# A change to a kernel

A Trainium2 kernel in Tile. Each change is traced through the code before it is run; then its result is given, and at the end why.

## The inputs

From the reference program:

~~~python
D_MODEL = 1024
BATCH = 1
SEQ = 1024
DEPTH = 2
HEAD_DIM = 64
A_Q_HEADS = 4
A_KV_HEADS = 2
A_RADIUS = 128
B_WIDTH = 256
SHORT_CONV = 3
C_HEADS = 4
C_Q_RANK = 256
C_KV_RANK = 128
C_NOPE_DIM = 64
C_ROPE_DIM = 32
C_V_DIM = 64
C_Q_BLOCK = 128
ROPE_THETA = 10000.0
D_HEADS = 4
D_PATTERNS = ((128, 1), (512, 4), (2048, 16))
REL_BUCKETS = 32
REL_MAX_DISTANCE = 1024
N_BIAS_HEADS = A_Q_HEADS + D_HEADS * len(D_PATTERNS)
MIX_WIDTH = A_Q_HEADS * HEAD_DIM + B_WIDTH + C_HEADS * C_V_DIM + D_HEADS * HEAD_DIM
IN_SPLITS = (A_Q_HEADS * HEAD_DIM, A_KV_HEADS * HEAD_DIM, A_KV_HEADS * HEAD_DIM,
             B_WIDTH, B_WIDTH, B_WIDTH,
             C_Q_RANK, C_KV_RANK, C_ROPE_DIM) + (D_HEADS * HEAD_DIM,) * (3 * len(D_PATTERNS))
IN_WIDTH = sum(IN_SPLITS)
D_FF = ((8 * D_MODEL // 3 + 127) // 128) * 128
FFN_CONV = 3
EPS = 1e-6
NEG = -1e30
kernel_name = 'hybrid_parallel_mixer_encoder'
_drawn_inputs = setup_inputs
def setup_inputs(seed: int = 0) -> dict:
    key = jax.random.key(seed)
    ks = jax.random.split(key, 18)
    f32 = jnp.float32
    def nrm(k, shape, scale):
        return jax.random.normal(k, shape, f32) * scale
    L = DEPTH
    return {
        'x': nrm(ks[0], (BATCH, SEQ, D_MODEL), 1.0),
        'c': nrm(ks[1], (BATCH, D_MODEL), 1.0),
        'positions': jnp.tile(jnp.arange(SEQ, dtype=jnp.int32)[None, :], (BATCH, 1)),
        'rel_bias': nrm(ks[2], (REL_BUCKETS, N_BIAS_HEADS), 0.5),
        'w_mod': nrm(ks[3], (L, D_MODEL, 6 * D_MODEL), 0.5 * D_MODEL ** -0.5),
        'b_mod': nrm(ks[4], (L, 6 * D_MODEL), 0.01),
        'norm_g': 1.0 + nrm(ks[5], (L, 4, D_MODEL), 0.1),
        'w_in': nrm(ks[6], (L, D_MODEL, IN_WIDTH), D_MODEL ** -0.5),
        'a_sink': nrm(ks[7], (L, A_Q_HEADS), 0.5),
        'b_conv': nrm(ks[8], (L, SHORT_CONV, B_WIDTH), SHORT_CONV ** -0.5),
        'c_norm_q': 1.0 + nrm(ks[9], (L, C_Q_RANK), 0.1),
        'c_norm_kv': 1.0 + nrm(ks[10], (L, C_KV_RANK), 0.1),
        'c_w_uq': nrm(ks[11], (L, C_Q_RANK, C_HEADS * (C_NOPE_DIM + C_ROPE_DIM)), C_Q_RANK ** -0.5),
        'c_w_ukv': nrm(ks[12], (L, C_KV_RANK, C_HEADS * (C_NOPE_DIM + C_V_DIM)), C_KV_RANK ** -0.5),
        'w_out': nrm(ks[13], (L, MIX_WIDTH, D_MODEL), MIX_WIDTH ** -0.5),
        'w_up': nrm(ks[14], (L, D_MODEL, 2 * D_FF), D_MODEL ** -0.5),
        'ffn_conv': nrm(ks[15], (L, FFN_CONV, 2 * D_FF), FFN_CONV ** -0.5),
        'w_down': nrm(ks[16], (L, D_FF, D_MODEL), D_FF ** -0.5),
    }
def setup_inputs(seed=0):
    import zlib
    import numpy as np
    out = dict(_drawn_inputs(seed))
    spreads = {}
    factors = {'a_sink': 200.0, 'c_norm_q': 8.0, 'c_norm_kv': 4.906, 'rel_bias': 4.291}
    for name, (base, spread) in spreads.items():
        noise = np.random.default_rng([zlib.crc32(name.encode()), seed]).standard_normal(out[name].shape)
        drawn = base * np.exp(spread * noise) if base else spread * noise
        out[name] = __import__('jax').numpy.asarray(drawn.astype(out[name].dtype))
    for name, factor in factors.items():
        out[name] = (out[name] * factor).astype(out[name].dtype)
    return out
~~~

## The kernel

This version passes the check below. Parts that the changes do not touch are left out, as marked.

~~~python
import math
from contextlib import ExitStack
from itertools import cycle
import numpy as np
import concourse.bass as bass
import concourse.tile as tile
from concourse import mybir
F32 = mybir.dt.float32
F32R = mybir.dt.float32r
I32 = mybir.dt.int32
AF = mybir.ActivationFunctionType
ALU = mybir.AluOpType
AX = mybir.AxisListType
PSUM = bass.MemoryType.PSUM
DRAM = bass.MemoryType.DRAM
DEPTH = 2
D = 1024
S = 1024
KT = 8
DFF = 2816
FT = DFF // 128
# ... lines 22 to 30 left out
PW = _o
# ... lines 32 to 49 left out
HALVES = (slice(0, 512), slice(512, 1024))
# ... lines 51 to 62 left out
    for off, ln, zero, st, rad, step in zip(OH_OFF, OH_LEN, OH_ZERO, OH_STRIDE, OH_RADIUS, OH_STEP):
# ... lines 64 to 67 left out
class Trunk:
    def __init__(self, ctx, tc, a):
        self.ctx, self.tc, self.nc, self.a = ctx, tc, tc.nc, a
        self.last = self.be = None
    def pool(self, name, bufs=1, **kw):
        return self.ctx.enter_context(self.tc.tile_pool(name=name, bufs=bufs, **kw))
    def tmp(self, tag):
        return self.t4.tile([128, 1026], F32, name=f"t{tag}", tag=f"t{tag}")[:, :1024]
# ... lines 76 to 80 left out
    def weight(self, src, n=1024, pool=None, tags=("wh", "wl"), eng=None, to=None):
        nc = self.nc
        raw = self.raw.tile([128, 1024], F32, name="raw", tag="raw")
# ... lines 84 to 129 left out
        for eng, acc in accs.items():
# ... lines 131 to 149 left out
    def temps(self, pool=None, tag="", x=None, more=False):
        if pool:
            bufs = {"acc": 1, "sq": 2, "t": 2 if x == "few" else 3, "x": 2}
            if more:
                bufs = {"acc": 3, "sq": 8, "t": 3, "x": 4}
            return lambda kind: pool.tile([128, 1024 if kind == "x" else 512], F32, name=kind, tag=kind + tag,
                                          bufs=bufs[kind])
        tags = {"acc": cycle("a"), "sq": cycle("bc"), "t": cycle("nbc")}
        def get(kind):
            if kind == "x":
                return x() if x else self.raw.tile([128, 1024], F32, name="raw", tag="raw")
            return self.tmp(next(tags[kind]))[:, :512]
        return get
    def setup(self):
        nc, a = self.nc, self.a
        c = self.const
        self.par = c.tile([128, PW], F32, name="par")
# ... lines 167 to 176 left out
    def open_u(self, name):
        self.uctx = ExitStack()
        self.ub = self.uctx.enter_context(self.tc.tile_pool(name=name, bufs=1, reuse_waits="tile", side="right"))
    def open_end(self):
        self.be = self.pool("be", reuse_waits="tile", side="right")
        return self.be
    def open_h(self, name):
        self.hctx = ExitStack()
        p = self.hctx.enter_context(self.tc.tile_pool(name=name, bufs=1, reuse_waits="tile", side="right"))
# ... lines 186 to 188 left out
    def open_shared(self, name):
        self.hctx = ExitStack()
        p = self.hctx.enter_context(self.tc.tile_pool(name=name, bufs=1, reuse_waits="tile", side="right"))
# ... lines 192 to 198 left out
        def mixed():
# ... lines 200 to 202 left out
        self.mixed = mixed
        return qlc, kls, rt, sc
    def tables(self):
        nc, a, tc = self.nc, self.a, self.tc
        with tc.tile_pool(name="tab", bufs=1, reuse_waits="tile") as p:
# ... lines 208 to 223 left out
    def rotary(self):
        nc, a, tc = self.nc, self.a, self.tc
        with tc.tile_pool(name="rot", bufs=1, reuse_waits="tile") as p:
# ... lines 227 to 238 left out
            def nearest(dst, src, scale):
                nc.vector.tensor_scalar(dst, src, scale, magic, op0=ALU.mult, op1=ALU.add)
                nc.vector.tensor_scalar(dst, dst, magic, None, op0=ALU.subtract)
            def fma(dst, x, s, y):
                nc.vector.scalar_tensor_tensor(dst, x, s, y, op0=ALU.mult, op1=ALU.add)
# ... lines 244 to 264 left out
            nc.vector.tensor_scalar(t, hi, -1.0, None, op0=ALU.mult)
            nc.vector.tensor_tensor(t, t, hi, op=ALU.max)
            nc.vector.tensor_scalar(t, t, -1.0, math.pi / 2, op0=ALU.mult, op1=ALU.add)
# ... lines 268 to 271 left out
            nc.vector.tensor_scalar(tbl[:, :, 32:48], tbl[:, :, 48:64], -1.0, None, op0=ALU.mult)
            nc.vector.tensor_copy(self.csk[:, :, 0:16], tbl[:, :, 0:16])
            nc.vector.tensor_copy(self.csk[:, :, 16:32], tbl[:, :, 48:64])
            for i in range(2):
                ps = self.psc.tile([128, 512], F32, name="pm", tag="psc")
                for j in range(4):
                    nc.tensor.transpose(ps[0:64, 128 * j:128 * j + 128], tbl[:, 4 * i + j, :], self.ident)
# ... lines 279 to 285 stand in the diff
            acc = room[u] if room else self.mc.tile([128, 512], F32, name="mc", tag="mc")
            for k in range(KT):
# ... lines 288 to 307 stand in the diff
        acc = mc.tile([128, n], F32, name="mc", tag="mc")
        row = mc.tile([1, 512 - n], F32, name="row", tag="row")
        ps = self.pj.tile([128, 512], F32, name="pj", tag="pj")[0:1, :512 - n]
        for k in range(KT):
            w = mr.tile([128, 512], F32, name="mr", tag="mr")
            at = 1024 * j + 512 * c
            nc.sync.dma_start(w, self.a["w_mod"][l, 128 * k:128 * k + 128, at:at + 512])
            s = self.cact[:, k:k + 1]
            if k == 0:
                nc.vector.tensor_scalar(acc, w[:, :n], s, None, op0=ALU.mult)
            else:
                nc.vector.scalar_tensor_tensor(acc, w[:, :n], s, acc, op0=ALU.mult, op1=ALU.add)
            nc.tensor.matmul(ps, s, w[:, n:], start=k == 0, stop=k == KT - 1)
        nc.scalar.activation(row, ps, AF.Copy)
        return l, j, [acc, row], 4 * c
    def mod_end(self, part):
        nc = self.nc
        l, j, accs, at = part
        ps = self.psc.tile([128, 512], F32, name="pm", tag="psc")
        blocks = [acc[:, at:at + 128] for acc in accs for at in range(0, acc.shape[1], 128)]
        for t, block in enumerate(blocks):
            nc.tensor.matmul(ps[:, t:t + 1], block, self.ones[0:block.shape[0], 0:1], start=True, stop=True)
        self.mod_put(l, j, at, len(blocks), ps)
    def mod_fold(self, part, t):
        nc = self.nc
        l, j, accs, _ = part
        r, s, m = (self.small() for _ in range(3))
        for u, acc in enumerate(accs):
            nc.vector.transpose(t, acc)
            nc.vector.tensor_reduce(r[:, 16 * u:16 * u + 16], t.rearrange("p (f i) -> p f i", i=32), axis=AX.X,
                                    op=ALU.add)
        nc.vector.tensor_copy(s[0:64], r[64:128])
        nc.vector.tensor_add(r[0:64], r[0:64], s[0:64])
        nc.vector.tensor_copy(s[0:32], r[32:64])
        nc.vector.tensor_add(r[0:32], r[0:32], s[0:32])
        for b in range(4):
            nc.vector.tensor_copy(m[32 * b:32 * b + 32, 0:8], r[0:32].rearrange("p (t b) -> p b t", b=4)[:, b])
        self.mod_put(l, j, 0, 8, m)
    def mod_put(self, l, j, at, n, m):
        nc = self.nc
        o = l * 48 + j * 8 + at
        nc.vector.tensor_add(self.mod[:, o:o + n], m[:, 0:n], self.par[:, _P["bmod"] + o:_P["bmod"] + o + n])
        g = {1: 0, 2: 1, 4: 2, 5: 3}.get(j)
        if g is not None:
            g = l * 32 + g * 8 + at
# ... lines 353 to 375 left out
    def dense_input(self, y, l, half, temp, adders):
# ... lines 377 to 389 left out
        self.t2, self.t3, self.t4w = [], [], []
        for i in range(4):
            j = 4 + i
            a, b, t12 = y[i], y[j], temp("x")
            t1, t2, t3, t4 = t12[:, n1], t12[:, n2], temp("sq"), temp("t")
# ... lines 395 to 403 left out
            for to, k, t, eng in ((self.t2, i, t2, None), (self.t4w, None, t4, nc.vector), (self.t3, j, t3, None)):
                room = self.te.tile([128, 1024], F32R, name="t4", tag=f"t4{i}") if k is None else self.new_y(k, F32R)
                self.split(room[:, n1], room[:, n2], t, eng)
                to.append((room[:, n1], room[:, n2]))
    def residual(self, y, l, g, hs, xsrc, dst, temp, adders=None, rs=None):
        nc, w = self.nc, hs.stop - hs.start
        rs = rs or self.rstd([t[:, hs] for t in y], D, temp, adders)
        for k in range(KT):
            yk = y[k][:, hs]
            if k % 2 == 0:
                xs = temp("x")[:, :2 * w]
# ... lines 415 to 422 left out
        nc.tensor.matmul(ps, wh, xh, start=first, stop=False, skip_group_check=True)
        nc.tensor.matmul(ps, wh, xl, start=False, stop=False, skip_group_check=True)
        return nc.tensor.matmul(ps, wl, xh, start=False, stop=last, skip_group_check=True)
# ... lines 426 to 438 left out
            ps = self.pj.tile([128, 512], F32, name="pj", tag="pj")
# ... lines 440 to 446 left out
        ks = [self.kp.tile([128, S], F32R, name="ks", tag="ks") for _ in range(2)]
        for half, ps in self.project(l, name, i):
# ... lines 449 to 462 left out
        for half, ps in self.project(l, name, i):
# ... lines 464 to 473 left out
    def new_v(self, tag, heads, pool=None, ones=True):
# ... lines 475 to 479 left out
        def taken(tt, h):
            at = 65 * (heads * tt + h)
            return v[:, at:at + 96]
        def put(t0, t1):
            return v[:, 65 * heads * t0:65 * heads * t1].rearrange("p (t h c) -> p t h c", h=heads, c=65)[..., 0:64]
        taken.tile = v
# ... lines 486 to 491 left out
        for half, ps in self.project(l, "av", 0):
# ... lines 493 to 500 left out
    def values(self, l, p):
# ... lines 502 to 507 left out
        room = [self.sp.tile([128, 1024], F32R, name=t, tag=t) for t in ("s20", "s21")]
        ws = [self.weight(src[:, k * w:min(k + n, KT) * w], min(n, KT - k) * w, to=room if k == n else None)
# ... lines 510 to 544 left out
    def scores(self, ps, ks, kt, q, q0, q1, first=True):
# ... lines 546 to 550 left out
        self.last = nc.tensor.matmul(ps, ks[:, c], ql[:, q0:q1], start=False, stop=True, skip_group_check=True)
    def weigh(self, o, v, h, pieces, s, n, scale=1.0, seen=None):
        nc = self.nc
        seen = set() if seen is None else seen
        for at in range(0, n, 512):
            w = min(512, n - at)
            nc.scalar.activation(s[:, at:at + w], s[:, at:at + w], AF.Exp, scale=scale)
            for tt, off, cs, co in pieces:
                if at <= off < at + w:
                    nc.tensor.matmul(o[0:96, co], v(tt, h), s[:, cs], start=co.start // 512 not in seen, stop=False,
                                     skip_group_check=True)
# ... lines 562 to 577 left out
        self.mark = nc.vector.tensor_mul(out(dst), nat(src), out(t[b:b + 64, :q]))
# ... lines 579 to 590 left out
    def half_a(self, l, h, half, ks, q, v, bias, o, es):
        nc = self.nc
        base = 512 * half
        s = self.sp.tile([128, 2048], F32, name="s", tag=next(self.turn))
        pieces, cover = [], {0: [], 1: [], 2: []}
# ... lines 596 to 601 left out
            ps = self.psc.tile([128, 512], F32, name="psc", tag="psc")
# ... lines 603 to 608 left out
        for slot, c in cover.items():
            at = 0
            for x0, x1 in sorted(c) + [(512, 512)]:
                if x0 > at:
                    nc.vector.memset(s[:, 512 * slot + at:512 * slot + x0], NEG)
                at = x1
# ... lines 615 to 636 left out
        ks = self.heads_k(l, "ak", 0, between=lambda: next(va))
# ... lines 638 to 649 left out
    def scores_d(self, p, h, ks, q):
# ... lines 651 to 653 left out
        pieces = []
        def put(off, ps, n, bc0, reps=1):
# ... lines 656 to 668 left out
                ps = self.psc.tile([128, 512], F32, name="psc", tag="psc")
# ... lines 670 to 676 left out
        elif p == 1:
            for kt in range(2):
                for i in range(0, 4, 2):
                    ps = self.psc.tile([128, 512], F32, name="psc", tag="psc")
                    for u in range(2):
# ... lines 682 to 684 left out
                        at, c0 = 1024 * kt + 256 * r, 512 * (r % 2) + r // 2
                        pieces.append((2 * r + kt, at, slice(at, at + 256), slice(c0, c0 + 511, 2)))
                    put(1024 * kt + 256 * i, ps, 512, 128 - 128 * kt, 2)
        else:
            for i in range(0, 8, 4):
                ps = self.psc.tile([128, 512], F32, name="psc", tag="psc")
                for u in range(4):
# ... lines 692 to 694 left out
                    pieces.append((j, 128 * j, slice(128 * j, 128 * j + 128), slice(c0, c0 + 509, 4)))
                put(128 * i, ps, 512, 0, 4)
        return s, pieces
    def attend_d(self, h, units, vs):
# ... lines 699 to 701 left out
        slots = [(r, s[:, at:at + 1024]) for r, (s, _) in zip(DILATION, units) for at in range(0, s.shape[1], 1024)]
# ... lines 703 to 717 left out
        for p, (s, pieces) in enumerate(units):
            self.weigh(o, vs[p], h, pieces, s, s.shape[1], seen=seen)
        den = self.denominators(o, 1024, nat, v3)
        self.store_mix(768 + 64 * h, self.normalise(None, o[0:64], 1024, 0, den, nat, v3))
    def modulations(self):
# ... lines 723 to 729 stand in the diff
        def pattern(p, i):
            ks = self.heads_k(l, f"dk{p}", i, DILATION[p])
            qs = self.heads_q(l, f"dq{p}", i, DILATION[p])
            return [self.scores_d(p, 2 * i + j, ks[j], qs[j]) for j in range(2)]
        vs, units = [], []
        for p in range(3):
            next(fill, None)
# ... lines 737 to 739 left out
        next(fill, None)
# ... lines 741 to 745 left out
    def product_b(self, l, i, t, o, halves=(0, 1)):
# ... lines 747 to 749 left out
        for half, ps in self.project(l, "bc", i, halves):
            nc.scalar.activation(t[:, 1 + 512 * half:513 + 512 * half], ps, AF.Copy)
        for half, ps in self.project(l, "bh", i, halves):
            hs = slice(1 + 512 * half, 513 + 512 * half)
            if i == 0:
                nc.scalar.activation(o[:, hs], ps, AF.Copy)
# ... lines 756 to 758 left out
    def finish_b(self, l, i, t, o):
        nc = self.nc
        o = o[:, :1024]
        self.conv3(o, t, lambda t: self.par[:, _P["bconv"] + l * 6 + t * 2 + i:_P["bconv"] + l * 6 + t * 2 + i + 1])
        for half, ps in self.project(l, "bb", i):
            hs = HALVES[half]
            if l == i == 0:
                nc.scalar.activation(t[:, hs], ps, AF.Copy)
                nc.gpsimd.tensor_mul(o[:, hs], o[:, hs], t[:, hs])
# ... lines 768 to 777 stand in the diff
        nc = self.nc
        out = {}
        for name, n, g in (("ckv", 1, _P["cnkv"] + l), ("cq", 2, _P["cnq"] + 2 * l)):
            hi = [self.lp.tile([128, S], F32R, name=f"{name}h{i}") for i in range(n)]
            lo = [self.lp.tile([128, S], F32R, name=f"{name}l{i}") for i in range(n)]
            raw = [(self.qp.tile([128, S], F32, name="raw", tag="qh") if n == 1 else
                    (self.lp if i else self.kp).tile([128, S], F32, name="raw", tag="ks")) for i in range(n)]
            for i in range(n):
                for half, ps in self.project(l, name, i):
                    nc.scalar.activation(raw[i][:, 512 * half:512 * half + 512], ps, AF.Copy)
            tags = {"acc": cycle("a"), "sq": cycle("b"), "t": cycle("n")}
            rs = self.rstd(raw, 128 * n, lambda kind: self.tmp(next(tags[kind])))
            for i in range(n):
                nc.vector.scalar_tensor_tensor(raw[i], raw[i], self.par[:, g + i:g + i + 1], rs,
                                               op0=ALU.mult, op1=ALU.mult)
                self.split(hi[i], lo[i], raw[i])
# ... lines 794 to 808 left out
    def key_rows(self, kt):
        nc = self.nc
        krh, krl = (self.lp.tile([128, S], F32R, name=n) for n in ("krh", "krl"))
        for i in range(2):
            ps = self.psc.tile([128, 512], F32, name="pm", tag="psc")
            for j in range(4):
                nc.tensor.transpose(ps[0:64, 128 * j:128 * j + 128], kt[:, 4 * i + j, :], self.ident)
            hs = slice(512 * i, 512 * i + 512)
            nc.scalar.activation(krh[64:128, hs], ps[0:64, :], AF.Copy)
# ... lines 818 to 826 left out
            ps = self.pj.tile([128, 512], F32, name="pj", tag="pj")
# ... lines 828 to 832 left out
    def group_c(self, l, lat, kr, v, wuk, wuq):
# ... lines 834 to 858 left out
                ps = self.pj.tile([128, 512], F32, name="pj", tag="pj")
# ... lines 860 to 866 left out
        ks, qs = keys(0), queries(0)
        end = lambda o, dst=None: self.normalise(dst, o[0:64], 1024, 64 if dst is not None else 0,
                                                 self.denominators(o, 1024))
        last = None
        for h in range(4):
# ... lines 872 to 881 left out
            last = o
# ... lines 883 to 888 left out
    def attend_c(self, l, h, quarter, kh, kl, qh, ql, v, o):
# ... lines 890 to 893 left out
        pieces = []
        for i in range(4):
            pool, tag = (self.pj, "pj") if i > 1 and h == 3 else (self.psc, "psc")
            ps = pool.tile([128, 512], F32, name="psc", tag=tag)
            for u in range(2):
                kt = 2 * i + u
                ts = slice(128 * kt, 128 * kt + 128)
                with self.behind():
                    self.last = self.mm3(ps[:, 256 * u:256 * u + 256], kh[:, ts], kl[:, ts], qh[:, qs],
                                         ql[:, qs], u == 0, True)
                pieces.append((kt, 256 * kt, slice(256 * kt, 256 * kt + 256), qs))
            nc.scalar.activation(s[:, 512 * i:512 * i + 512], ps, AF.Copy)
# ... lines 906 to 913 left out
        for eng, c0, c1 in ((nc.vector, 0, 4), (nc.gpsimd, 7, 8), (nc.vector, 4, 7)):
            s3 = s[:, 256 * c0:256 * c1].rearrange("p (s q) -> p s q", q=256)
            eng.tensor_sub(s3, s3, m.unsqueeze(1).broadcast_to([128, c1 - c0, 256]))
        self.weigh(o, v, h, pieces, s, 2048, 96.0 ** -0.5)
    def mixer(self, l):
        tc, nc = self.tc, self.nc
        with ExitStack() as e:
            def p(n, b, ctx=e, **kw):
                return ctx.enter_context(tc.tile_pool(name=f"{n}{l}", bufs=b, reuse_waits="tile", **kw))
            self.cp = p("cp", 1)
            self.vp, self.kp, self.qp = p("vp", 1), p("kp", 3), p("qp", 2)
            with ExitStack() as e2:
                self.qlp, self.bp, self.sp = p("qlp", 1, e2), p("bp", 1, e2), p("sp", 1, e2)
                self.vst = p("vst", 2, e2)
                self.ql = [self.qlp.tile([128, S], F32R, name=f"ql{h}") for h in range(2)]
                for h in range(2):
                    nc.gpsimd.memset(self.ql[h][64 - 64 * h:128 - 64 * h].bitcast(F32), 0.0)
                self.turn = cycle(("s00", "s01", "s10"))
# ... lines 932 to 935 left out
            tb, ob = (self.kp.tile([128, 1026], F32, name="u", tag="ks") for _ in range(2))
# ... lines 937 to 941 left out
            self.cs = self.lp.tile([128, S], F32, name="cs")
            nc.vector.memset(self.cs[0:64, :], 1.0)
            nc.sync.dma_start(self.cs[64:128, :], self.csd)
            self.finish_b(l, 1, tb, ob)
            kr = self.key_rows(self.key_rope())
# ... lines 947 to 952 stand in the diff
            self.group_c(l, lat, kr, v, wuk, wuq)
    def project_out(self, l, y, between):
        nc = self.nc
        order = ORDER_MIX
        with self.tc.tile_pool(name=f"wo{l}", bufs=1, reuse_waits="tile") as wo:
            def load(m, eng=None):
                at = (None, ("wh", "wl")) if m < 2 else (self.fw, ("uh", "ul")) if m < 5 else (wo, (f"oh{m}", f"ol{m}"))
                return self.weight(self.a["w_out"][l, m], 1024, *at, eng=eng)
            ws = [load(m) for m in range(2)]
# ... lines 962 to 964 left out
            for half in range(2):
                hs = HALVES[half]
# ... lines 967 to 969 left out
            ws += [load(m, nc.vector) for m in range(2, 4)]
            def products(half, ms, pools, turns):
                hs = HALVES[half]
                ps = [pool.tile([128, 512], F32, name="pw", tag=tag) for pool, tag in pools]
                for i, k in sorted(((i, k) for i in range(len(ms)) for k in order),
                                   key=lambda t: order.index(t[1]) if turns else t[0]):
                    w, ks = ws[ms[i]], slice(128 * k, 128 * k + 128)
                    self.mm3(ps[i], w[0][:, ks], w[1][:, ks], self.hh[k][:, hs], self.hl[k][:, hs],
                             k == order[0], k == order[-1])
                    if k == order[-1]:
                        nc.scalar.activation(y[ms[i]][:, hs], ps[i], AF.Copy)
            pj, psc = (self.pj, "pj"), (self.psc, "psc")
            products(0, range(4), (pj, pj, psc, psc), True)
            ws += [load(m) for m in range(4, 8)]
            for m in range(4, 8):
                products(0, (m,), (pj,), False)
            between[0]()
            for m in (2, 3, 4, 5, 0, 1, 6, 7):
                products(1, (m,), (pj,), False)
                if m == 0:
                    between[1]()
    def pair(self, dt=F32R):
        pool, tags = ((self.fw, ("uh", "ul")), (self.w, ("wh", "wl")))[next(self.turn)]
# ... lines 993 to 998 left out
    def up_weight(self, l, t):
        return self.weight(self.a["w_up"][l, t], to=self.pair())
    def quarter(self, ps, w, at, xs, first=True, last=True, order=None):
        nc = self.nc
        for i, (xh, xl) in enumerate(xs):
            ks = slice(at + 128 * i, at + 128 * i + 128)
            nc.tensor.matmul(ps, w[0][:, ks], xh, start=first and i == 0, stop=False, skip_group_check=True)
            nc.tensor.matmul(ps, w[0][:, ks], xl, start=False, stop=False, skip_group_check=True)
        for i, (xh, _) in enumerate(xs):
            ks = slice(at + 128 * i, at + 128 * i + 128)
            nc.tensor.matmul(ps, w[1][:, ks], xh, start=False, stop=last and i == len(xs) - 1, skip_group_check=True)
    def dense_up(self, l, early):
        nc, tc = self.nc, self.tc
        n1, n2 = HALVES
        b11 = [(self.hh[i][:, n1], self.hl[i][:, n1]) for i in range(4)]
        b21 = [(self.hh[i][:, n1], self.hl[i][:, n1]) for i in range(4, 8)]
        b22 = [(self.hh[i][:, n2], self.hl[i][:, n2]) for i in range(4, 8)]
# ... lines 1016 to 1026 stand in the diff
                u = pool.tile([128, 1026], F32, name="u", tag=tag)
# ... lines 1028 to 1043 stand in the diff
                raw = self.raw.tile([128, 1024], F32, name="raw", tag="raw")
                nc.sync.dma_start(raw, self.a["w_up"][l, FT + t])
                a11, a12, a21, a22 = (r[:, h] for r in (gate, raw) for h in HALVES)
                w1 = self.pair() if whole else None
                w2, w3 = self.pair(), self.pair()
                if whole:
                    self.split(*w1, gate)
                w4 = [a2p.tile([128, 512], F32R, name=t, tag=t) for t in ("vh", "vl")]
                s1, s2 = sums[:, 0:512], sums[:, 512:1024]
                nc.vector.tensor_add(s1, a21, a22)
                nc.vector.tensor_sub(s2, s1, a11)
                self.split(*w4, a22)
                nc.vector.tensor_sub(a21, a11, a21)
                nc.vector.tensor_sub(a22, a12, s2)
# ... lines 1058 to 1114 stand in the diff
        with tc.tile_pool(name=f"dq{l}", bufs=4, reuse_waits="tile") as dq:
# ... lines 1116 to 1123 stand in the diff
                    pool, *tags = pools[n]
                    yield [pool.tile([128, 1024], F32R, name=t, tag=t) for t in tags]
            def load(ks, names):
                room = pairs(names)
                ops = []
                for k in ks:
                    rows = slice(128 * k, 128 * k + 128)
                    wd = self.weight(self.a["w_down"][l, rows, :], to=next(room))
                    act = self.fetch(self.actd[rows, :], next(room), nc.vector if k % 2 else None)
                    ops.append((wd, act))
                return ops
            def load_half(ks, hs, names):
                room = pairs(names)
                wds = [self.weight(self.a["w_down"][l, 128 * k:128 * k + 128, :], to=next(room)) for k in ks]
                ops = []
                for k, wd, t in zip(ks, wds, next(room)):
                    act = t[:, 0:512], t[:, 512:1024]
                    self.fetch(self.actd[128 * k:128 * k + 128, hs], act, nc.vector if k % 2 else None)
                    ops.append((wd, act))
                return ops
            def multiply(ps, ops, m, cs):
                ms, n = slice(128 * m, 128 * m + 128), len(ops)
                for i, (wd, act) in enumerate(ops):
# ... lines 1147 to 1152 stand in the diff
                    else:
                        po, ps = None, [self.psc.tile([128, 512], F32, name="psc", tag="psc") for _ in range(2)]
                    for half in range(2):
                        multiply(ps[half], ops, m, HALVES[half])
                    for d, p in [(y[m], po)] if po else [(y[m][:, h], q) for h, q in zip(HALVES, ps)]:
                        self.mark = nc.vector.tensor_copy(d, p) if first else nc.vector.tensor_add(d, d, p)
            def some(ops, hs, cs, begun=None):
                for m in range(8):
                    pool, tag = (self.pj, "pj") if m % 2 else (self.psc, "psc")
                    ps = pool.tile([128, 512], F32, name="pd", tag=tag)[:, :cs.stop - cs.start]
                    multiply(ps, ops, m, cs)
# ... lines 1164 to 1190 stand in the diff
                some(ops, HALVES[0], HALVES[0])
                ended, rest = HALVES[0], slice(768, 1024)
                for hs in slice(512, 768), rest:
                    todo = []
                    some(ops, hs, hs, lambda: todo.append(end(ended)))
                    with tc.issue_after(self.mark.ins):
                        todo[0]()
# ... lines 1198 to 1212 stand in the diff
        self.const = self.pool("const")
        self.raw, self.w = self.pool("raw", 2), self.pool("w", 2)
        self.t4, self.sm = self.pool("t4"), self.pool("sm", 8)
        self.pj, self.psc = self.pool("pj", 2, space=PSUM), self.pool("psc", 2, space=PSUM)
        self.po = self.pool("po", 2, space=PSUM)
        dram = self.pool("dram", 1, space=DRAM)
        self.mixd = dram.tile([D, S], F32, name="mixd")
        self.xd = dram.tile([D, S], F32, name="xd")
# ... lines 1221 to 1226 stand in the diff
        xsrc = a["x"]
        def residuals(name):
            ctx = ExitStack()
            p = ctx.enter_context(tc.tile_pool(name=name, bufs=1, reuse_waits="tile"))
            self.new_y = lambda k, dt=F32: p.tile([128, S], dt, name="y", tag=f"y{k}")
# ... lines 1232 to 1236 left out
        with tc.tile_pool(name="m0", bufs=10, reuse_waits="tile") as mr, \
                tc.tile_pool(name="m1", bufs=2, reuse_waits="tile") as mc, \
                tc.tile_pool(name="n0", bufs=1, reuse_waits="tile") as bd:
            temps = [self.temps(bd, str(half)) for half in range(2)]
            def stats(half):
                for k in range(KT):
                    nc.sync.dma_start(y[k][:, HALVES[half]], xsrc[128 * k:128 * k + 128, HALVES[half]])
                return self.rstd([t[:, HALVES[half]] for t in y], D, temps[half], (nc.vector,))
            rs = [stats(0), stats(1)]
            for c in range(2):
                for j in (1, 0):
                    self.mod_end(self.mod_both(0, j, c, mr, mc))
                for half in range(2):
                    self.modulated(y, 0, 0, 0, HALVES[half], temps[half], None, rs[half], range(4 * c, 4 * c + 4))
        self.tables()
        ctx.close()
        for l in range(DEPTH):
            self.mixer(l)
            ctx, y = residuals(f"y{l}")
            t = self.temps()
            def token_half(half, t):
                return (lambda: self.residual(y, l, 1, HALVES[half], xsrc, self.xd, t, adders[half]),
                        lambda: self.dense_input(y, l, half, t, adders[half]))
# ... lines 1260 to 1265 stand in the diff
                        for part in token_half(1, self.temps(bd, x="few")):
                            part()
                    self.dense_up(l, early)
                def layer_end(hs):
                    half, end = hs.start // 512, l == DEPTH - 1
                    xt = lambda: self.fw.tile([128, 1024], F32, name="x", tag="ul")
                    if end:
                        t = self.temps(self.be or self.open_end(), more=True)
# ... lines 1274 to 1283 stand in the diff
                    def apply():
                        self.residual(y, l, 3, hs, self.xd, a["out"] if end else self.xd, t, rs=rs)
                        if not end:
                            self.modulated(y, l + 1, 0, 0, hs, t, adders[half])
                    return apply
                y = [self.new_y(k) for k in range(KT)]
                self.dense_down(l, y, layer_end)
            ctx.close()
            xsrc = self.xd
def prepare(inputs):
# ... lines 1294 to 1298 left out
    a["par"] = c(np.concatenate([
# ... lines 1300 to 1346 left out
~~~

## The check

Each version is built for the chip and then run in the instruction-level simulator with its race detector on. The run must end, and the outputs must be finite and agree with the reference within bounds. A version can fail by a data race, a semaphore race, a deadlock, NaN or inf, wrong values, a read of memory that it has not written, or a refusal by the build. The simulator fills memory that was never written with NaN and refuses most reads of bytes that still belong to an earlier tile. Tile gives a tile its slot at its first write; tiles of one tag take their slots in the order in which the code first writes them, while other ready work may be reordered; a deadlock over slots is found when the kernel is built.

## Change 1, to the kernel above

~~~diff
--- before.py
+++ after.py
@@ -279,7 +279,7 @@
                 cs = self.tmp("n")[0:64, :512]
                 nc.vector.tensor_copy(cs, ps[0:64, :])
                 nc.sync.dma_start(self.csd[:, 512 * i:512 * i + 512], cs)
-    def mod_sum(self, l, j, room=None):
+    def mod_pieces(self, l, j, room=None):
         nc = self.nc
         accs = []
         for u in range(2):
@@ -288,20 +288,26 @@
                 if room:
                     w = room[2 + (8 * u + k) % (len(room) - 2)]
                 else:
-                    w = self.mr.tile([128, 512], F32, name="mr", tag=f"mr{u}")
+                    w = self.mr.tile([128, 512], F32, name="mr", tag="mr")
                 at = 1024 * j + 512 * u
                 nc.sync.dma_start(w, self.a["w_mod"][l, 128 * k:128 * k + 128, at:at + 512])
                 s = self.cact[:, k:k + 1]
-                if u and not room:
-                    nc.scalar.activation(w if k else acc, w, AF.Copy, scale=s)
-                    if k:
-                        nc.gpsimd.tensor_add(acc, acc, w)
-                elif k == 0:
+                if k == 0:
                     nc.vector.tensor_scalar(acc, w, s, None, op0=ALU.mult)
                 else:
                     nc.vector.scalar_tensor_tensor(acc, w, s, acc, op0=ALU.mult, op1=ALU.add)
+                yield
             accs.append(acc)
         return l, j, accs, 0
+    def modulate(self, jobs):
+        for l, j in jobs:
+            part = yield from self.mod_pieces(l, j)
+            self.mod_fold(part, self.mr.tile([128, 512], F32, name="mr", tag="mr"))
+            yield
+    def advance(self, n):
+        with self.tc.issue_after(self.mark.ins):
+            for _ in range(n):
+                next(self.pieces, None)
     def mod_both(self, l, j, c, mr, mc):
         nc = self.nc
         n = 128
@@ -723,7 +729,12 @@
         tiles = [self.sp.tile([128, 2048], F32, name="room", tag=t) for t in ("s10", "s11")]
         room = [t[:, at:at + 512] for t in tiles for at in range(0, 2048, 512)]
         for j in (2, 4, 3):
-            part = self.mod_sum(0, j, room)
+            pieces = self.mod_pieces(0, j, room)
+            try:
+                while True:
+                    next(pieces)
+            except StopIteration as done:
+                part = done.value
             yield
             self.mod_fold(part, room[2])
     def group_d(self, l, fill):
@@ -768,10 +779,13 @@
             else:
                 nc.vector.tensor_mul(o[:, hs], o[:, hs], ps)
         nc.sync.dma_start(self.mixd[256 + 128 * i:384 + 128 * i, :], o)
-    def conv3(self, o, t, cw):
+    def conv3(self, o, t, cw, scalar=False):
         nc = self.nc
         n = o.shape[1]
-        nc.vector.tensor_scalar(o, t[:, 0:n], cw(0), None, op0=ALU.mult)
+        if scalar:
+            nc.scalar.activation(o, t[:, 0:n], AF.Copy, scale=cw(0))
+        else:
+            nc.vector.tensor_scalar(o, t[:, 0:n], cw(0), None, op0=ALU.mult)
         for i in (1, 2):
             nc.vector.scalar_tensor_tensor(o, t[:, i:i + n], cw(i), o, op0=ALU.mult, op1=ALU.add)
     def latents(self, l):
@@ -947,6 +961,9 @@
             v = self.values_c(lat, wuk)
             self.hctx.close()
             self.uctx.close()
+            if l == 0:
+                self.mods = ExitStack()
+                self.mc, self.mr = (p(n, 2, self.mods, side="right") for n in ("mc", "mr"))
             self.qlc, kls, rt, self.sc = self.open_shared(f"hmid{l}")
             self.kls = cycle(kls)
             self.rt = [rt[:, 512 * i:512 * i + 512] for i in range(2)]
@@ -1016,11 +1033,12 @@
         t1 = [(self.hh[i][:, n2], self.hl[i][:, n2]) for i in range(4)]
         t2, t3, t4 = self.t2, self.t3, self.t4w
         c1, c2 = slice(1, 513), slice(513, 1025)
-        ahead = 5
-        with tc.tile_pool(name=f"ux{l}", bufs=4, reuse_waits="tile") as ux, \
+        ahead = 8
+        kept = self.kept
+        with tc.tile_pool(name=f"ux{l}", bufs=2, reuse_waits="tile") as ux, \
                 tc.tile_pool(name=f"u2{l}", bufs=2, reuse_waits="tile") as u2p, \
                 tc.tile_pool(name=f"a2{l}", bufs=1, reuse_waits="tile") as a2p:
-            places = cycle(("tc", "tn", "ux", "ux", "ux", "ux"))
+            places = cycle(("tc", "tn", "ux", "ux"))
             def u_tile():
                 tag = next(places)
                 pool = ux if tag == "ux" else self.t4
@@ -1028,16 +1046,14 @@
                 nc.gpsimd.memset(u[:, 0:1], 0.0)
                 nc.gpsimd.memset(u[:, 1025:1026], 0.0)
                 return u
-            def begin(w1, between=None):
-                u = u_tile()
+            def begin(u, w1, between=None):
                 x = self.pj.tile([128, 512], F32, name="pj", tag="pj")
                 self.quarter(x, w1, 0, b11)
                 nc.scalar.activation(u[:, c2], x, AF.Copy)
                 if between:
-                    between(u)
+                    between()
                 self.quarter(x, w1, 512, b21, False)
                 nc.scalar.activation(u[:, c1], x, AF.Copy)
-                return u
             def sums(t, whole):
                 gate, sums = self.pair(F32)
                 nc.sync.dma_start(gate, self.a["w_up"][l, t])
@@ -1058,57 +1074,79 @@
                 self.split(*w2, sums)
                 self.split(*w3, raw)
                 return w1, w2, w3, w4
-            def rest(u, w2, w3, w4, uv):
-                state = {}
-                def head(u, mixed=False):
-                    yb = self.psc.tile([128, 512], F32, name="psc", tag="psc")
+            class Pair:
+                def __init__(p, u, ws):
+                    p.u, p.uv = u, u_tile()
+                    _, p.w2, p.w3, p.w4 = ws
+                    p.y, p.x = self.psc.tile([128, 512], F32, name="psc", tag="psc"), None
                     zw = self.po.tile([128, 1024], F32, name="po", tag="po")
-                    z, w = zw[:, 0:512], zw[:, 512:1024]
-                    u2 = u2p.tile([128, 512], F32, name="u2", tag="u2")
-                    jobs = ((yb, w2, 512, t2), (z, w2, 0, t1), (w, w4, 0, t4))
-                    if mixed:
-                        for i in range(4):
-                            for ps, wx, at, xs in jobs:
-                                ks = slice(at + 128 * i, at + 128 * i + 128)
-                                for a, b in ((0, 0), (0, 1), (1, 0)):
-                                    nc.tensor.matmul(ps, wx[a][:, ks], xs[i][b], start=i == a == b == 0,
-                                                     stop=i == 3 and a == 1, skip_group_check=True)
+                    p.z, p.w = zw[:, 0:512], zw[:, 512:1024]
+                    p.u2 = u2p.tile([128, 512], F32, name="u2", tag="u2")
+                    p.p4 = (p.w, p.w4, 0, t4)
+                def taken(p):
+                    nc.vector.tensor_add(p.u2, p.y, p.u[:, c2])
+                    nc.scalar.activation(p.uv[:, c2], p.z, AF.Copy)
+                def head(p):
+                    self.quarter(p.y, p.w2, 512, t2)
+                    self.quarter(p.z, p.w2, 0, t1)
+                    self.quarter(*p.p4)
+                    p.taken()
+                def tail(p):
+                    u, uv = p.u, p.uv
+                    if p.x is None:
+                        self.quarter(p.y, p.w3, 0, t3, False)
+                        nc.vector.tensor_add(uv[:, c1], p.y, u[:, c2])
                     else:
-                        for job in jobs:
-                            self.quarter(*job)
-                    nc.vector.tensor_add(u2, yb, u[:, c2])
-                    nc.scalar.activation(uv[:, c2], z, AF.Copy)
-                    state.update(y=yb, z=z, w=w, u2=u2)
-                def tail(u):
-                    yb, z, w, u2 = (state[k] for k in ("y", "z", "w", "u2"))
-                    self.quarter(yb, w3, 0, t3, False)
-                    nc.vector.tensor_add(uv[:, c1], yb, u[:, c2])
-                    self.quarter(z, w3, 512, b22, False)
-                    nc.vector.tensor_add(u[:, c2], z, u2)
-                    nc.vector.tensor_add(uv[:, c2], uv[:, c2], uv[:, c1])
-                    nc.vector.tensor_add(uv[:, c1], uv[:, c1], w)
-                return head, tail
+                        nc.vector.tensor_add(uv[:, c1], p.x, p.u2)
+                    self.quarter(p.z, p.w3, 512, b22, False)
+                    nc.vector.tensor_add(u[:, c2], p.z, p.u2)
+                    nc.gpsimd.tensor_add(uv[:, c2], uv[:, c2], uv[:, c1])
+                    nc.vector.tensor_add(uv[:, c1], uv[:, c1], p.w)
+                    return u, uv
             def gated(t, us):
                 cv = [self.tmp(x) for x in "ab"]
                 for o, u, m in zip(cv, us, (t, FT + t)):
                     base = _P["fconv"] + l * 132 + m
-                    self.conv3(o, u, lambda i: self.par[:, base + 44 * i:base + 44 * i + 1])
+                    self.conv3(o, u, lambda i: self.par[:, base + 44 * i:base + 44 * i + 1], True)
                 nc.scalar.activation(cv[0], cv[0], AF.Gelu_apprx_tanh)
-                nc.vector.tensor_mul(cv[0], cv[0], cv[1])
+                self.mark = nc.vector.tensor_mul(cv[0], cv[0], cv[1])
                 nc.sync.dma_start(self.actd[128 * t:128 * t + 128, :], cv[0])
-            begun = [begin(early[t] if t < len(early) else self.up_weight(l, t)) for t in range(ahead)]
-            for t in range(FT):
-                w1, w2, w3, w4 = sums(t, t >= ahead)
+            for t in range(ahead):
+                u = u_tile()
+                begin(u, early[t] if t < len(early) else self.up_weight(l, t))
+                nc.scalar.dma_start(kept[128 * t:128 * t + 128, :], u[:, 1:1025])
+            def kept_pair(t):
+                ws, u = sums(t, False), u_tile()
+                nc.sync.dma_start(u[:, 1:1025], kept[128 * t:128 * t + 128, :])
+                return Pair(u, ws)
+            two = [kept_pair(t) for t in range(2)]
+            jobs = []
+            for p in two:
+                p.x = self.pj.tile([128, 512], F32, name="pj", tag="pj")
+                jobs += [(p.y, p.w2, 512, t2), (p.z, p.w2, 0, t1), (p.x, p.w3, 0, t3)]
+            jobs.insert(2, two[0].p4)
+            for i in range(4):
+                for ps, w, at, xs in jobs:
+                    ks = slice(at + 128 * i, at + 128 * i + 128)
+                    for a, b in ((0, 0), (0, 1), (1, 0)):
+                        nc.tensor.matmul(ps, w[a][:, ks], xs[i][b], start=i == a == b == 0, stop=i == 3 and a == 1,
+                                         skip_group_check=True)
+            self.quarter(*two[1].p4)
+            for p in two:
+                p.taken()
+            for t, p in enumerate(two):
+                gated(t, p.tail())
+            for t in range(2, FT):
                 if t < ahead:
-                    u, uv = begun[t], u_tile()
-                    head, tail = rest(u, w2, w3, w4, uv)
-                    head(u, t == 0)
+                    p = kept_pair(t)
+                    p.head()
                 else:
-                    uv = u_tile()
-                    head, tail = rest(None, w2, w3, w4, uv)
-                    u = begin(w1, head)
-                tail(u)
-                gated(t, (u, uv))
+                    ws, u = sums(t, True), u_tile()
+                    p = Pair(u, ws)
+                    begin(u, ws[0], p.head)
+                gated(t, p.tail())
+                if t >= ahead:
+                    self.advance(3)
     def dense_down(self, l, y, end):
         nc, tc = self.nc, self.tc
         last = l == DEPTH - 1
@@ -1116,8 +1154,6 @@
             self.hctx.close()
             right = ExitStack()
             dp = right.enter_context(tc.tile_pool(name=f"dp{l}", bufs=8, reuse_waits="tile", side="right"))
-            self.mc, self.mr = (right.enter_context(tc.tile_pool(name=f"{n}{l}", bufs=b, reuse_waits="tile",
-                                                                 side="right")) for n, b in (("mc", 2), ("mr", 1)))
             pools = {"f": (self.fw, "uh", "ul"), "w": (self.w, "wh", "wl"), "q": (dq, "qh", "ql"), "p": (dp, "ph", "pl")}
             def pairs(names):
                 for n in names:
@@ -1147,6 +1183,8 @@
                     self.mm3(ps, wd[0][:, ms], wd[1][:, ms], act[0][:, cs], act[1][:, cs], i == 0, i == n - 1)
             def whole(ops, first):
                 for m in range(8):
+                    if m:
+                        self.advance(1 if len(ops) < 4 else 2)
                     if m % 3 < 2:
                         po = self.po.tile([128, 1024], F32, name="po", tag="po")
                         ps = [po[:, 0:512], po[:, 512:1024]]
@@ -1164,27 +1202,11 @@
                     self.mark = nc.vector.tensor_add(y[m][:, hs], y[m][:, hs], ps)
                     if begun and m == 0:
                         begun()
-            steps = [(2, "fwfw"), (4, "p" * 8), (4, "qqqqfwff")] + \
-                ([(2, "pppp")] * 4 if last else [(4, "p" * 8)])
-            mods = {0: (0, 5), 1: (1, 1), 2: (1, 0), 3: (1, 2), 4: (1, 4), 5: (1, 3)} if not last else {1: (1, 5)}
-            part, k = None, 0
-            def background(step):
-                if part:
-                    with tc.issue_after(self.mark.ins):
-                        self.mod_fold(part, self.mr.tile([128, 512], F32, name="mr", tag="mr0"))
-                if step in mods:
-                    return self.mod_sum(*mods[step])
-            step = 0
-            for n, names in steps:
-                ops = load(range(k, k + n), names)
-                whole(ops, k == 0)
-                part = background(step)
-                step += 1
-                if n == 4 and not last:
-                    part = background(step)
-                    step += 1
+            k = 0
+            for n, names in [(2, "fwfw"), (4, "p" * 8), (4, "qqqqfwff")] + \
+                    ([(2, "pppp")] * 4 if last else [(4, "p" * 8), (2, "wwqq")]):
+                whole(load(range(k, k + n), names), k == 0)
                 k += n
-            part = background(step)
             if last:
                 ops = load(range(k, FT), "wwqqqqff")
                 right.close()
@@ -1198,15 +1220,16 @@
                     ended = hs
                 end(rest)()
             else:
-                final = [range(at, at + 2) for at in range(k, FT, 2)]
-                whole_half = slice(0, 512)
-                room = ("wwq", "qqq")
-                for j, ks in enumerate(final):
-                    some(load_half(ks, HALVES[0], room[j % 2]), HALVES[0], whole_half)
+                final, part = [range(at, at + 2) for at in range(k, FT, 2)], slice(0, 512)
+                for ks in final:
+                    some(load_half(ks, HALVES[0], "ppp"), HALVES[0], part)
+                while next(self.pieces, self) is not self:
+                    pass
                 right.close()
+                rest = [load_half(ks, HALVES[1], names) for ks, names in zip(final, ("wwq", "qqq", "fff"))]
                 end(HALVES[0])()
-                for j, ks in enumerate(final):
-                    some(load_half(ks, HALVES[1], room[j % 2]), HALVES[1], whole_half)
+                for ops in rest:
+                    some(ops, HALVES[1], part)
                 end(HALVES[1])()
     def run(self):
         nc, tc, a = self.nc, self.tc, self.a
@@ -1221,6 +1244,7 @@
         self.brow = dram.tile([16, OH_W], F32, name="brow")
         self.csd = dram.tile([64, S], F32, name="csd")
         self.actd = dram.tile([DFF, S], F32, name="actd")
+        self.kept = dram.tile([1024, S], F32, name="kept")
         self.vd = [dram.tile([S, 260], F32, name=f"vd{p}") for p in range(2)]
         self.brep = [dram.tile([4, 128, n], F32, name=f"brep{i}") for i, n in enumerate(OH_LEN)]
         self.setup()
@@ -1260,6 +1284,7 @@
             with tc.tile_pool(name=f"fw{l}", bufs=3, reuse_waits="tile") as self.fw:
                 self.project_out(l, y, token_half(0, t))
                 self.turn = cycle((0, 0, 0, 1, 1))
+                self.pieces = self.modulate([(0, 5), (1, 1), (1, 0), (1, 2), (1, 4), (1, 3)] if l == 0 else [])
                 with tc.tile_pool(name=f"te{l}", bufs=1, reuse_waits="tile") as self.te:
                     early = [self.up_weight(l, t) for t in range(2)]
                     with tc.tile_pool(name=f"bd{l}", bufs=1, reuse_waits="tile", side="right") as bd:
@@ -1274,10 +1299,9 @@
                     elif half:
                         t = lambda kind: xt() if kind == "x" else self.fw.tile([128, 512], F32, name=kind, tag="uh")
                     else:
-                        raw = lambda: self.raw.tile([128, 1024], F32, name="raw", tag="raw")
-                        turn = cycle((raw, xt))
-                        t = self.temps(x=lambda: next(turn)())
+                        t = self.temps()
                     if not (half or end):
+                        self.mods.close()
                         self.open_u(f"ub{l + 1}")
                         self.open_h(f"hin{l + 1}")
                     rs = self.rstd([k[:, hs] for k in y], D, t, adders[half])
~~~

### Trace

1. Hunks in order.
- `mod_sum` becomes the generator `mod_pieces`: one tag `mr`, Vector only, a `yield` per piece. `modulate` and `advance` are new.
- `modulations` drives the generator by hand over `room`.
- `conv3` gains `scalar`, which puts the first tap on the Scalar engine.
- `mixer` opens `mc` and `mr` (2 buffers each, right side) in layer 0, held in `self.mods`.
- `dense_up`: `ahead` 5 to 8, `ux` 4 to 2, a `kept` DRAM spill, class `Pair`, and the first two tiles computed jointly.
- `dense_down`: the `mods` tables and `background` go; `advance` and a drain come in; names and groups change.
- `run`: `kept`, `self.pieces`, `self.mods.close()`, plain `self.temps()` in half 0.

2. `modulations`. For each j in (2, 4, 3), the loop runs 16 `next` calls and then takes `done.value`, which is the tuple `(l, j, accs, 0)`. `StopIteration` is caught inside the outer generator, so it does not escape. With `room` set, the Vector branch is the one used before. Nothing is altered in value.

3. `conv3` with `scalar=True`: `activation(o, t[:, 0:n], AF.Copy, scale=cw(0))`. `cw(0)` is a [128,1] SBUF column of `par`. The Trainium skill's ScalarE page says scale may be a per-partition pointer operand, and all operands are in SBUF. Legal.

4. `u` slots. `places` is tc, tn, ux, ux. The eight early trips take tc, tn, ux, ux twice, and each is freed after its store to `kept`. `kept` has 1024 rows = 8 × 128; row blocks 0 to 7 are written as `u[:, 1:1025]` and read back into the same columns, with the edge columns zeroed by `u_tile`. Pair 0 takes tc and tn, pair 1 both ux. At t=2 tc and tn come again, after `gated(0, …)`. Four tiles live, four slots. The stores and loads pass through the DRAM tile, which Tile tracks.

5. PSUM in the joint start. Two `y` fill the two `psc` banks, two `zw` fill four `po` banks, two `x` fill the two `pj` banks: eight. Jobs after the insert: y0, z0, w0, x0, y1, z1, x1. `start=i == a == b == 0` is true once per job, and every job has its own 2 KiB bank, so no `first_mm` clears another group's bits. `taken` forms u2 = y + u[c2]; `tail` adds x, giving the earlier y + w3·t3 + u[c2]. The sums agree.

6. Does `a2p` with one buffer per tag deadlock? `sums(1)` writes `w4` into the slot of pair 0, so it needs all of w0's matmuls done. x1 at i=0 needs w3 of pair 1, which follows that split through the overwrite of `a22`. In code order w0 at i=1..3 comes after x1 at i=0. Those w0 matmuls depend only on pair 0's `w4` and `t4`, in another bank, so they are ready work that may be moved ahead. No dependency cycle remains.

7. Pair rotation. Calls 0 to 7 go f f f w w f f f. Sums 0 takes w, w, f; sums 1 takes f, f, w. The last w reuses the gate and sums slots of sums 0, freed by `tensor_sub(a22, a12, s2)` and `split(*w2, sums)`. At most three fw and two w pairs are live.

8. Pools on the right. `mods` opens before `hmid0`; `hctx` closes, `dp` opens and closes with `right.close()`, then `mods.close()`. That is last in, first out. Space: `mods` adds 8 KiB from group C on, while `ux` gives back about 8 KiB in `dense_up`. The totals depend on left-out sizes and cannot be formed.

9. `dense_down`, layer 0: 2+4+4+4+2 = 16, and `final` covers 16 to 21 in three groups. "ppp" fits 8 `dp` slots. `rest` holds w 2, q 1+3 = 4, f 3, exactly the buffers; `end(HALVES[0])` now uses raw and t4, not fw. The drain loop ends when `next` returns `self`. In order.

10. Who now computes each modulation? The needed set is (l, j) for l in 0, 1 and j in 0 to 5. `mod_both(0, j, c, …)` gives (0,1) and (0,0). `modulations` gives (0,2), (0,4), (0,3). The removed table for layer 0 gave (0,5), (1,1), (1,0), (1,2), (1,4), (1,3). The removed table for the last layer was `{1: (1, 5)}`.

11. The new line is `self.modulate([(0, 5), (1, 1), (1, 0), (1, 2), (1, 4), (1, 3)] if l == 0 else [])`. The six jobs match the old layer 0 table. Layer 1 gets an empty list, so `advance` does nothing there and `self.pieces` ends at once. The pair (1, 5) appears nowhere in the new code, and `background`, its only printed producer, is removed.

12. Does anything read it? `mod_put` maps `{1: 0, 2: 1, 4: 2, 5: 3}`, so j=5 makes entry g=3 of the gate table, at 1·32 + 3·8 = 56 for layer 1, from `self.mod` columns 88 to 95. `apply` calls `self.residual(y, l, 3, hs, self.xd, a["out"] if end else self.xd, …)` with l=1, hence g=3 of layer 1. The indexing line in `residual` is left out, but the g argument and the old (1,5) job agree on that use.

13. Could those columns hold something else? Their creation is in left-out lines of `setup`; no printed line fills them. Layer 0's j=5 writes columns 40 to 47 and gate block 24, not these. If they belong to the constant pool, no earlier tile held the bytes, and the simulator presents NaN there. The residual multiplies by it and the result goes to `a["out"]`, for every row and both halves.

14. Could layer 1 draw on leftover pieces of layer 0? The drain exhausts that generator, and layer 1 replaces `self.pieces`. No.

15. Weighing: the slots, PSUM groups and pool order hold; the space total stays open. The missing (1, 5) does not depend on the schedule: the last residual of layer 1 is expected to use never-written gate columns, and NaN should reach the output. A report as an unwritten read is the nearest alternative, but since such memory is simply filled with NaN, the NaN itself is the likelier first sign.

Verdict before the run: it produces NaN or inf (chance of passing: 4 in 100).

### Result

The version read memory that it had not written, or went out of bounds.

~~~text
RuntimeError: Attempt to read data for sbuf tensor gm_103 (id: 12) accessed memory that's uninitialized
~~~

## Trying a fix

Steps 10 to 13 found it: no job is left for (1, 5). The message's `gm_103` is likely the gate table whose layer 1 block at 56 the last `residual` reads. A repair through `modulate` must supply the job while `mc` and `mr` are open, hence in layer 0's list.

~~~diff
--- before.py
+++ after.py
@@ -1285,5 +1285,5 @@
                 self.project_out(l, y, token_half(0, t))
                 self.turn = cycle((0, 0, 0, 1, 1))
-                self.pieces = self.modulate([(0, 5), (1, 1), (1, 0), (1, 2), (1, 4), (1, 3)] if l == 0 else [])
+                self.pieces = self.modulate([(0, 5), (1, 1), (1, 0), (1, 2), (1, 4), (1, 3), (1, 5)] if l == 0 else [])
                 with tc.tile_pool(name=f"te{l}", bufs=1, reuse_waits="tile") as self.te:
                     early = [self.up_weight(l, t) for t in range(2)]
~~~

The seventh job writes the missing gate block. Seven jobs take 119 steps; `dense_up` advances 42 and `whole` 56, so the drain loop runs the last 21 before `right.close()` and `self.mods.close()`. No tile or pool is added, so space is unchanged. The build already passed. What remains is a second fault behind the first, such as a race or a bound on values in layer 1's end. Chance of passing: 88 in 100.

The patched version passed the check.

The pass confirms that the added (1, 5) job closes the unwritten read; the patched version was not run on a chip. It cures: the gate is computed, and nothing of the change is given up. "hence in layer 0's list" is too strict, since layer 1's `dense_down` could open `mc` and `mr` again, as the removed lines did. "No tile or pool is added" is true of pools only: the seventh job takes more tiles of the tags `mc` and `mr`, but in the buffers already reserved, so the space is indeed unchanged. The tie of `gm_103` to the gate table leans on left-out lines.

## Why change 1 failed

The rule that unwritten memory may as a rule not be read is the checker's. Before the change, `{1: (1, 5)}` and `background` gave the last layer its own producer. A chip would likely be harmed too: the gate of the final residual would be whatever SBUF held (not run; the indexing is not printed).

The trace in hindsight. The cause was reached, but the way it would first show was wrong: the run stopped at the read itself, not at a NaN in an output. Steps 10 to 12 decided it, by listing every (l, j) and finding no producer of (1, 5). Recounted, 88 to 95 and 56 hold. Step 2 counts 16 `next` calls per job; there are 17, the last of which raises `StopIteration`, and nothing rests on the difference.

Step 13, "The residual multiplies by it and the result goes to `a["out"]`", is false here: the bytes are filled with NaN, but the message shows the read refused as uninitialized. Step 15, "the NaN itself is the likelier first sign", is false for the same reason.

The result settles that the program builds, so the space total left open in step 8 and the slot cycle asked about in step 6 stopped nothing. The patched version passed with one more job and no new tag or pool. Steps 12 and 13 leaned on left-out lines for the indexing and creation of the table.

To carry over. When scattered background jobs are gathered into one list, write out every (layer, index) pair that a later stage reads and match each to a producer, the last layer's own branch included. A table left without a producer can be stopped at its first read, before any NaN reaches an output.
